# A change to a kernel

A Trainium2 kernel in Tile. Each change is traced through the code before it is run; then its result is given, and at the end why.

## The inputs

From the reference program:

~~~python
D_MODEL = 1024
BATCH = 1
SEQ = 1024
DEPTH = 2
CHUNK = 64
Q_BLOCK = 128
ATTN_WIDTH = D_MODEL // 2
RWKV_WIDTH = D_MODEL - ATTN_WIDTH
ATTN_HEADS = 4
ATTN_HEAD_DIM = ATTN_WIDTH // (2 * ATTN_HEADS)
ROT_DIM = ATTN_HEAD_DIM // 4
ROPE_THETA = 500000.0
SUBLN_EPS = 1e-5
RWKV_HEAD_SIZE = 64
RWKV_HEADS = RWKV_WIDTH // RWKV_HEAD_SIZE
W_LORA = max(32, int(round(1.8 * RWKV_WIDTH ** 0.5 / 32)) * 32)
A_LORA = max(32, int(round(1.8 * RWKV_WIDTH ** 0.5 / 32)) * 32)
G_LORA = max(32, int(round(0.6 * RWKV_WIDTH ** 0.8 / 32)) * 32)
GN_EPS = 64e-5
RWKV_IN = 3 * RWKV_WIDTH + W_LORA + A_LORA + G_LORA
IN_W = 3 * ATTN_WIDTH + RWKV_IN
N_EXPERT_GROUPS = 4
EXPERTS_PER_GROUP = 8
N_EXPERTS = N_EXPERT_GROUPS * EXPERTS_PER_GROUP
TOP_K = 2
D_EXPERT = D_MODEL // 4
ROW_BLOCK = 128
NORM_EPS = 1e-6
kernel_name = "hymba_diffattn_rwkv7_hmoe_adaln"
~~~

The reference program's inputs, by name, type and shape:

~~~text
x: float32 [1, 1024, 1024]
c: float32 [1, 1024]
positions: int32 [1, 1024]
ada_w: float32 [2, 1024, 6144]
ada_b: float32 [2, 6144]
norm1_g: float32 [2, 1024]
norm2_g: float32 [2, 1024]
w_in: float32 [2, 1024, 3232]
w_out: float32 [2, 1024, 1024]
attn_lambda: float32 [2, 4, 64]
attn_subln_g: float32 [2, 128]
rwkv_shift_mu: float32 [2, 1696]
rwkv_w0: float32 [2, 512]
rwkv_w_up: float32 [2, 32, 512]
rwkv_a0: float32 [2, 512]
rwkv_a_up: float32 [2, 32, 512]
rwkv_g_up: float32 [2, 96, 512]
rwkv_k_k: float32 [2, 512]
rwkv_k_a: float32 [2, 512]
rwkv_r_k: float32 [2, 8, 64]
rwkv_lnx_g: float32 [2, 512]
rwkv_lnx_b: float32 [2, 512]
moe_w_group: float32 [2, 1024, 4]
moe_b_group: float32 [2, 4]
moe_w_router: float32 [2, 1024, 32]
moe_b_router: float32 [2, 32]
moe_w_gate: float32 [2, 32, 1024, 256]
moe_w_up: float32 [2, 32, 1024, 256]
moe_w_down: float32 [2, 32, 256, 1024]
final_g: float32 [1024]
~~~

## The kernel

This version passes the check below. Parts that the changes do not touch are left out, as marked.

~~~python
import itertools
import math
from contextlib import ExitStack
import numpy as np
import concourse.bass as bass
import concourse.tile as tile
from concourse import mybir
from concourse._compat import with_exitstack
F32 = mybir.dt.float32
F32R = mybir.dt.float32r
BF16 = mybir.dt.bfloat16
I32 = mybir.dt.int32
AF = mybir.ActivationFunctionType
OP = mybir.AluOpType
AX = mybir.AxisListType
PSUM = bass.MemoryType.PSUM
DRAM = bass.MemoryType.DRAM
T = 1024
D = 1024
NT = 8
NK = 8
L = 2
IN_W = 3232
RW0 = 1536
# ... lines 25 to 31 left out
INV_FREQ = [float(np.float32(500000.0) ** np.float32(-i / 16.0)) for i in range(0, 16, 2)]
class Trunk:
# ... lines 34 to 40 stand in the diff
        return self.tc.tile_pool(**kw)
    def rsqrt(self, pool, x, n, eps, scale, name):
# ... lines 43 to 49 left out
        for _ in range(3):
# ... lines 51 to 54 left out
    def dump(self, name, src):
        if name in self.dbg:
            self.nc.sync.dma_start(self.dbg[name], src)
# ... lines 58 to 131 left out
    def conditioning(self, work, psum):
# ... lines 133 to 135 left out
        pt = psum.tile([128, 8], F32, name="c_ps", tag="aa")
        nc.tensor.transpose(pt, crow, self.ident[0:8, 0:8])
        cc = work.tile([128, 8], F32, name="c_cm")
        nc.vector.tensor_copy(cc, pt)
        th = work.tile([128, 8], F32, name="c_th")
        nc.scalar.activation(th, cc, AF.Tanh, scale=0.5)
        nc.vector.tensor_scalar(th, th, 0.5, 0.5, op0=OP.mult, op1=OP.add)
        nc.vector.tensor_mul(cc, cc, th)
        self.crep = self.cst.tile([128, 8, 32], F32, name="crep")
        nc.vector.tensor_copy(self.crep, cc[:, :, None].to_broadcast([128, 8, 32]))
        for l in range(L):
            self.mrow[l] = self.dram.tile([12, 4, 128], F32, name=f"mrow{l}")
            self.mv[l] = self.cst.tile([128, 16], F32, name=f"mv{l}")
# ... lines 149 to 170 stand in the diff
                pt = psum.tile([128, 128], F32, name="ada_t", tag="aa")
                nc.tensor.transpose(pt, mE, self.ident)
                nc.vector.tensor_copy(self.mv[l][:, 4 * b:4 * b + 4], pt[:, 0:128:32])
            else:
                nc.scalar.dma_start(self.mrow[l][b], mE.rearrange("(j r) n -> j r n", r=32)[:, 0, :])
            yield
    def mod_row(self, l, j):
        return self.mrow[l].rearrange("b j n -> (b j n)")[1024 * j:1024 * j + 1024]
    def params(self, l, work, psum):
# ... lines 180 to 182 left out
        def put(r0, n, src):
            q.dma_start(rows[r0:r0 + n], src.rearrange("(t p) -> t p", p=128))
# ... lines 185 to 196 left out
        ps = psum.tile([128, 42], F32, name="prow_ps", tag="aa")
# ... lines 198 to 215 left out
    def norm1(self, l, tile_of, work, psum):
# ... lines 217 to 221 left out
        for g in range(2):
# ... lines 223 to 239 left out
            for k in range(NK):
                pt = psum.tile([128, 4, 128], F32, name="n1_t", tag="aa")
                for i in range(4):
                    nc.tensor.transpose(pt[:, i, :], xs[i][:, k * 128:(k + 1) * 128], self.ident)
                tmp = work.tile([128, 512], F32, name="n1_tmp", tag="n1_tmp", bufs=2)
                nc.scalar.activation(tmp, pt.rearrange("p a b -> p (a b)"), AF.Identity,
                                     bias=self.mv[l][:, k:k + 1], scale=g1[:, k:k + 1])
                hi, lo = self.hh[k][:, 512 * g:512 * g + 512], self.hl[k][:, 512 * g:512 * g + 512]
                (nc.scalar.copy if k % 2 else nc.vector.tensor_copy)(hi, tmp)
                nc.vector.tensor_tensor(lo, tmp, hi.bitcast(F32), op=OP.subtract)
    def store_h(self):
        for g in range(2):
            for k in range(NK):
                for j, x in enumerate((self.hh[k], self.hl[k])):
                    self.nc.scalar.dma_start(self.hd[4 * g:4 * g + 4, :, j, k, :].rearrange("t p n -> p t n"),
                                           x[:, 512 * g:512 * g + 512].bitcast(F32).rearrange("p (t n) -> p t n", n=128))
    def split_w(self, wp, srcs, n, tag, k0=0, nk=NK, bufs=None, raw=None):
        nc = self.nc
        if raw is None:
            raw = wp.tile([128, nk, n], F32, name=f"{tag}_raw", tag=f"{tag}_raw", bufs=2)
        for off, src in srcs:
            m = src.shape[1]
            nc.sync.dma_start(raw[:, :, off:off + m], src[128 * k0:128 * (k0 + nk)].rearrange("(k p) n -> p k n", p=128))
        hi = wp.tile([128, nk, n], F32R, name=f"{tag}_hi", tag=f"{tag}_hi", bufs=bufs)
        lo = wp.tile([128, nk, n], F32R, name=f"{tag}_lo", tag=f"{tag}_lo", bufs=bufs)
# ... lines 265 to 271 stand in the diff
        for s in range(2):
            sl = slice(512 * s, 512 * s + 512)
            for k in range(NK):
# ... lines 275 to 280 stand in the diff
        nc.scalar.activation(dst, ps[0:rows], AF.Identity, bias=0.0, scale=self.omu[0:rows, m:m + 1])
        nc.vector.scalar_tensor_tensor(dst[:, 1:T], ps[0:rows, 0:T - 1], self.mu[0:rows, m:m + 1], dst[:, 1:T],
                                       op0=OP.mult, op1=OP.add)
    def first_weights(self, l, stack, side):
        w_in = self.a["w_in"][l]
        wp = stack.enter_context(self.pool(name=f"wA{l}", bufs=2, side=side))
        wl1 = self.split_w(wp, [(0, w_in[:, 3136:3232]), (96, w_in[:, 3072:3104])], 128, "wa")
        wl2 = wp.tile([128, NK, 32], F32, name="wa2", bufs=1)
        self.nc.sync.dma_start(wl2, w_in[:, 3104:3136].rearrange("(k p) n -> p k n", p=128))
        wk = self.split_w(wp, [(0, w_in[:, RW0 + 512:RW0 + 640])], 128, "wa")
        self.wA = wp, wl1, wl2, wk
    def rwkv_a(self, l, psum, side, beside):
        nc, a = self.nc, self.a
        w_in = a["w_in"][l]
        with ExitStack() as s:
            rp = s.enter_context(self.pool(name="rA", bufs=1, side=side))
            ep = s.enter_context(self.pool(name="eA", bufs=1, side=side))
            if self.wA is None:
                self.first_weights(l, s, side)
            wp, wl1, wl2, wk = self.wA
# ... lines 301 to 310 stand in the diff
            nc.scalar.activation(self.sg[0:96], l1[0:96], AF.Tanh, scale=0.5)
            nc.vector.tensor_scalar(self.sg[0:96], self.sg[0:96], 0.5, 0.5, op0=OP.mult, op1=OP.add)
            nc.scalar.activation(l1[96:128], l1[96:128], AF.Tanh)
            p2 = psum.tile([128, T], F32, name="pj2", tag="pj")
            for s_ in range(2):
                sl = slice(512 * s_, 512 * s_ + 512)
                for i in range(2):
                    for j, h in enumerate((self.hh, self.hl)):
                        for q in range(4):
                            nc.tensor.matmul(p2[32 * q:32 * q + 32, sl], wl2[:, 2 * q + i, :], h[2 * q + i][:, sl].bitcast(F32),
                                             start=(i == 0 and j == 0), stop=(i == 1 and j == 1), tile_position=(0, 32 * q))
# ... lines 322 to 327 left out
                nc.scalar.dma_start(a_up[32 * q:32 * q + 32], a["rwkv_a_up"][l])
            self.store_h()
# ... lines 330 to 336 stand in the diff
            self.spill = []
            self.bsum = self.lay.tile([128, 4, 8, 2], F32, name="bsum", tag="bsum")
            for hp in range(4):
                krv(hp)
                sp = {n: self.dram.tile(sh, F32, name=f"sp_{n}{hp}", tag=f"sp_{n}{hp}_{l}") for n, sh in (
                    ("z", [128, 3, 2, 8, 128]), ("av", [128, 2, 8, 128]), ("dr", [128, 2, 16, 64]))}
# ... lines 343 to 348 stand in the diff
                if hp == 2:
                    next(sv, None)
    def rwkv_half(self, l, hp, half, rp, ep, psum, krv, l1, l2, w_up, a_up, sp):
        nc = self.nc
        H = 512
        tk = slice(H * half, H * half + H)
        c8 = slice(8 * half, 8 * half + 8)
        def tl(name, shape=None, pool=rp):
            return pool.tile(shape or [128, H], F32, name=name, tag=name)
# ... lines 358 to 360 left out
        avt, z = tl("avt", [128, 2, 4, 128]), tl("z", [128, 3, 2, 4, 128])
        arv, bkb, rk = tl("arv", [128, 4, 8, 64]), tl("bkb", [128, 2, 8, 64]), tl("rk")
        bk, P, u, kk, ta, th = tl("bk", [128, 2, 8, 64]), tl("P"), tl("u"), tl("kk"), tl("ta"), tl("th")
        sq = tl("sq", pool=ep)
        nc.scalar.activation(sq, k, AF.Square, scale=self.k_k[:, hp:hp + 1])
        nb = psum.tile([128, H], F32, name="nb", tag="m2")
        nc.tensor.matmul(nb, self.bd.rearrange("p a b -> p (a b)"), sq, start=True, stop=True)
        nv, nrm = tl("nv", pool=ep), tl("nrm", pool=ep)
# ... lines 369 to 377 left out
        nc.scalar.activation(th, zw, AF.Tanh, bias=self.hw0[:, hp:hp + 1], scale=0.5)
        nc.scalar.activation(ta, za, AF.Tanh, bias=self.ha0[:, hp:hp + 1], scale=0.5)
        nc.vector.tensor_scalar(th, th, 1.0, None, op0=OP.add)
# ... lines 381 to 413 left out
        for src, dst in ((bkb, z[:, 0]), (arv[:, 2:4], avt)):
            for j in range(2):
                x = src[:, j].rearrange("p c t -> p (c t)")
                ps = psum.tile([128, 4, 128], F32, name="tp", tag="aa")
# ... lines 418 to 436 left out
        for hp, blk, ps, rs in blocks():
# ... lines 438 to 442 left out
        tmp = work.tile([128, 32, 32], F32, name="sv_m", tag=tags[2], bufs=1)
# ... lines 444 to 450 left out
        for hp, blk, ps, rs in blocks():
# ... lines 452 to 460 left out
        for hp in range(4):
# ... lines 462 to 479 left out
    def rwkv_front(self, t, pool, psum):
# ... lines 481 to 483 left out
        lo = [slice(64 * p, 64 * p + 32) for p in range(2)]
        up = [slice(64 * p + 32, 64 * p + 64) for p in range(2)]
# ... lines 486 to 491 left out
        ps = psum.tile([128, 8, 32], F32, name="rb_q", tag="rb")
# ... lines 493 to 498 left out
        ps = psum.tile([128, 8, 64], F32, name="rb_x", tag="rb")
# ... lines 500 to 504 left out
        ps = psum.tile([128, 8, 32], F32, name="rb_t", tag="rb")
# ... lines 506 to 522 left out
        for par in range(2):
            ps = psum.tile([128, 4, 2, 64], F32, name="rb_m", tag="rb")
            for i in range(4):
                for h in range(2):
                    o = slice(64 * h, 64 * h + 64)
                    nc.tensor.matmul(ps[o, i], w[rows[par], 2 * i + h, :], zz[rows[par], :, 0, i, o], start=True, stop=True,
                                     tile_position=(64 * par, 64 * h))
# ... lines 530 to 533 left out
        for par in range(2):
            ps = psum.tile([128, 4, 64], F32, name="rb_g", tag="rb")
            for i in range(4):
                for j in range(2):
                    for h in range(2):
                        o = slice(64 * h, 64 * h + 64)
                        nc.tensor.matmul(ps[o, i], zz[rows[par], 0, j, i, o], e[rows[par], 3 - 2 * j, i, o], start=(j == 0), stop=(j == 1),
                                         tile_position=(64 * par, 64 * h))
            nc.scalar.copy(ggp[:, par], ps)
            yield
    def rwkv_back(self, hp, half, t, pool, psum):
# ... lines 545 to 566 left out
        ps = psum.tile([128, 4, 128], F32, name="rb_y", tag="rb")
        for i in range(4):
            for h in range(2):
                n = slice(64 * h, 64 * h + 64)
                for j in range(3):
                    for par in range(2):
                        o = slice(64 * par, 64 * par + 64)
                        if j == 0:
                            nc.tensor.matmul(ps[o, i, n], mr[:, 1, 2 * i + par, :], sb[:, 2 * i + par, n], start=True, stop=False,
                                             tile_position=(0, 64 * par))
                        else:
                            nc.tensor.matmul(ps[o, i, n], zz[o, 1, j - 1, i, n], e[o, 5 - 2 * j, i, n], start=False, stop=(j == 2),
                                             tile_position=(64 * par, 64 * par))
        nc.scalar.copy(y, ps)
        yield
# ... lines 582 to 591 left out
        cs = slice(128 * hp, 128 * hp + 128)
        bo = e[:, 1]
        bs = self.bsum[:, hp, 4 * half:4 * half + 4].rearrange("p t h -> p (t h)").unsqueeze(2).to_broadcast([128, 8, 64])
# ... lines 595 to 599 left out
        ps = psum.tile([128, 4, 128], F32, name="rb_gt", tag="rb")
        for i in range(4):
            tl = 4 * half + i
            nc.tensor.matmul(ps[:, i, :], self.sg[0:96, 128 * tl:128 * tl + 128], self.g_up[:, cs], start=True, stop=True)
        nc.vector.tensor_mul(y, y, ps)
        nc.sync.dma_start(self.ad[half][:, :, 512 + 128 * hp:640 + 128 * hp], y)
        yield
    def rwkv_b(self, l, pool, psum):
        nc = self.nc
        self.states = pool.tile([128, 9, 128], F32, name="b_sb")
        nc.gpsimd.memset(self.states, 0.0)
        units = [(hp, half) for hp in range(4) for half in range(2)]
        tiles = {0: self.rwkv_load(l, *units[0], pool)}
        back = iter(())
        for u in range(len(units) + 1):
            if u + 1 < len(units):
                tiles[u + 1] = self.rwkv_load(l, *units[u + 1], pool)
            front = self.rwkv_front(tiles[u], pool, psum) if u < len(units) else iter(())
            live = [back, front]
            while live:
# ... lines 620 to 624 left out
                if live:
                    yield
            if u < len(units):
                back = self.rwkv_back(*units[u], tiles.pop(u), pool, psum)
    def attn_consts(self, l, work, tmp):
        nc, a = self.nc, self.a
        li = lambda_init_of(l)
        tmp = tmp.tile([128, T], F32, name="lam_v", tag="at_wt", bufs=1)
# ... lines 633 to 645 left out
    def qkv(self, l, h, pool, small, keep, psum, spare=None):
        nc = self.nc
        w_in = self.a["w_in"][l]
        raw = [None] * 4
        if spare is not None:
            raw[2:] = [spare.tile([128, T], F32, name=f"wb_raw{q}", tag=f"at_p{q}")[:, 0:768].rearrange("p (k n) -> p k n", k=2) for q in range(2)]
# ... lines 652 to 658 left out
        for t in range(NT):
# ... lines 660 to 665 left out
            for k in range(NK):
                hi, lo = w[k // 2]
# ... lines 668 to 705 left out
        qs, ks, kl, _ = self.stacks[h]
        mx = pool.tile([128, 2, 2], F32, name="at_mx", tag="at_mx")
# ... lines 708 to 767 left out
    def attn_finish(self, pend, pool, psum, st):
# ... lines 769 to 774 left out
        if t % 4 == 3:
# ... lines 776 to 778 left out
            (nc.gpsimd if h == 3 else nc.sync).dma_start(self.ad[t // 4][:, :, 128 * h:128 * h + 128], hs["o"])
    def late_params(self, l, work):
        nc, a = self.nc, self.a
        self.lnx = work.tile([128, 2, 512], F32, name="lnx", tag="lnx")
        nc.scalar.dma_start(self.lnx[:, 0, :], a["rwkv_lnx_g"][l].partition_broadcast(128))
        nc.scalar.dma_start(self.lnx[:, 1, :], a["rwkv_lnx_b"][l].partition_broadcast(128))
        self.g_up = work.tile([96, 512], F32, name="g_up", tag="g_up")
        nc.scalar.dma_start(self.g_up, a["rwkv_g_up"][l])
    def out_proj(self, l, x_src, pool, psum, side, wside, early):
        nc, a = self.nc, self.a
        w_out = a["w_out"][l]
        with ExitStack() as s:
            wp = s.enter_context(self.pool(name="wO", bufs=8, side=wside))
            tp = s.enter_context(self.pool(name="tO", bufs=2, side=side))
            bc = s.enter_context(self.pool(name="bcO", bufs=1, side=side))
            w = {}
            for half in range(2):
                for q in range(4):
                    w[half, q] = self.split_w(wp, [(0, w_out[:, 512 * half:512 * half + 512])], 512, "wo", k0=2 * q, nk=2)
            gt1, sh2, g2 = (bc.tile([128, D], F32, name=n) for n in ("gt1", "sh2", "g2"))
            wr, br = bc.tile([128, NK, 36], F32, name="wr"), bc.tile([128, 36], F32, name="br")
            def vectors():
                for m, j in ((gt1, 2), (g2, 4), (sh2, 3)):
                    nc.gpsimd.dma_start(m, self.mod_row(l, j).partition_broadcast(128))
                n2 = tp.tile([128, D], F32, name="n2g", tag="n2_j", bufs=1)
                nc.sync.dma_start(n2, a["norm2_g"][l].partition_broadcast(128))
                nc.vector.scalar_tensor_tensor(g2, g2, 1.0, n2, op0=OP.add, op1=OP.mult)
                nc.sync.dma_start(wr[:, :, 0:4], a["moe_w_group"][l].rearrange("(k p) n -> p k n", p=128))
                nc.sync.dma_start(wr[:, :, 4:36], a["moe_w_router"][l].rearrange("(k p) n -> p k n", p=128))
                nc.sync.dma_start(br[:, 0:4], a["moe_b_group"][l].partition_broadcast(128))
                nc.sync.dma_start(br[:, 4:36], a["moe_b_router"][l].partition_broadcast(128))
            st = {}
            def begin(t):
                mt = tp.tile([128, D], F32, name="mt", tag="mt")
                nc.sync.dma_start(mt, self.ad[t // 4][:, t % 4, :])
                pt = psum.tile([128, 8, 128], F32, name="mT_ps", tag="mT")
                for k in range(NK):
                    nc.tensor.transpose(pt[:, k, :], mt[:, 128 * k:128 * k + 128], self.ident)
                hi = tp.tile([128, 8, 128], F32R, name="mT_hi", tag="mT_hi")
                lo = tp.tile([128, 8, 128], F32R, name="mT_lo", tag="mT_lo")
                nc.scalar.copy(hi, pt)
                nc.vector.tensor_tensor(lo, pt, hi.bitcast(F32), op=OP.subtract)
                st[t] = (hi, lo)
            def product(t):
                nc.sync.dma_start(self.xm[:, t, :], x_src(t))
                hi, lo = st[t]
                po = psum.tile([128, D], F32, name="po", tag="po", bufs=2)
                for half in range(2):
                    for k in range(NK):
                        whi, wlo = w[half, k // 2]
                        o = po[:, 512 * half:512 * half + 512]
                        nc.tensor.matmul(o, hi[:, k, :], whi[:, k % 2, :], start=(k == 0), stop=False)
# ... lines 831 to 833 left out
            def finish(t):
                po = st.pop(t)
                xm = self.xm[:, t, :]
                junk = tp.tile([128, D], F32, name="n2_j", tag="n2_j", bufs=1)
                nc.vector.tensor_tensor(junk, po, gt1, op=OP.mult)
                nc.vector.tensor_add(xm, xm, junk)
                ss = tp.tile([128, 1], F32, name="n2_ss", tag="n2_ss")
                nc.scalar.activation(junk, xm, AF.Square, accum_out=ss)
                rs = self.rsqrt(tp, ss, 1, NORM_EPS, 1.0 / D, "n2")
                h2 = tp.tile([128, D], F32, name="h2", tag="h2")
                nc.vector.scalar_tensor_tensor(h2, xm, rs, g2, op0=OP.mult, op1=OP.mult)
                (nc.vector if t == NT - 1 else nc.gpsimd).tensor_tensor(h2, h2, sh2, op=OP.add)
                nc.gpsimd.dma_start(self.h2d[128 * t:128 * t + 128, :], h2)
                pl = psum.tile([128, 36], F32, name="pl", tag="pl")
                h2T = tp.tile([128, 8, 128], F32, name="h2T", tag="h2T")
                for g in range(2):
                    pt = psum.tile([128, 4, 128], F32, name="h2T_ps", tag="h2T")
                    for k in range(4):
                        nc.tensor.transpose(pt[:, k, :], h2[:, 512 * g + 128 * k:512 * g + 128 * k + 128], self.ident)
                    nc.scalar.copy(h2T[:, 4 * g:4 * g + 4, :], pt)
                for k in range(NK):
                    nc.tensor.matmul(pl, h2T[:, k, :], wr[:, k, :], start=(k == 0), stop=(k == NK - 1))
                nc.vector.tensor_add(self.lg[:, t, :], pl, br)
            self.route_init(pool)
            for step in range(NT + 2):
                if step < NT:
                    begin(step)
                if 0 <= step - 1 < NT:
                    product(step - 1)
                if 0 <= step - 2 < NT:
                    finish(step - 2)
                    if step % 2:
                        if step >= 5:
                            self.route_rank(step - 5, tp, psum)
                        self.route_select(step - 3, tp)
                if step == 1:
                    vectors()
                if step == 2:
                    early()
            self.route_rank(6, tp, psum)
# ... lines 874 to 877 left out
            self.route_tables(self.R["tab"], slice(0, 32), tp)
    def route_init(self, keep):
        nc = self.nc
        def tl(name, shape, dt=F32):
            return keep.tile(shape, dt, name="r_" + name)
        R = self.R = {n: tl(n, sh) for n, sh in (
# ... lines 884 to 891 left out
    def route_select(self, t, w):
        nc, R = self.nc, self.R
        tt = slice(t, t + 2)
        def tl(name, n):
            return w.tile([128, 2, n], F32, name="r_" + name, tag="r_" + name, bufs=1)
# ... lines 897 to 926 left out
    def route_rank(self, t, w, psum):
# ... lines 928 to 936 left out
        tmp = w.tile([128, 2, 2, 32], F32, name="r_tmp", tag="r_tmp", bufs=1)
# ... lines 938 to 944 left out
        for j, n in enumerate(("code", "wt")):
# ... lines 946 to 958 left out
        nc.vector.tensor_single_scalar(self.idx_g[:, dst], self.idx_s[:, dst], 1, op=OP.arith_shift_right)
        nc.vector.tensor_copy(self.wsl[:, dst], tab[:, n:2 * n])
# ... lines 961 to 967 stand in the diff
        nb_i = tl("nb_i", [128, 32], I32)
        nc.vector.tensor_scalar(nb_i, cnt, 127.0, None, op0=OP.add)
        nc.vector.tensor_single_scalar(nb_i, nb_i, 7, op=OP.arith_shift_right)
        nb = tl("nb", [128, 32])
        nc.vector.tensor_copy(nb, nb_i)
        nc.vector.tensor_scalar(nb, nb, -1.0, 0.0, op0=OP.add, op1=OP.max)
        oe = tl("oe", [128, 32])
        nc.vector.tensor_tensor_scan(oe, ones[:, 0:32], nb, 0.0, op0=OP.mult, op1=OP.add)
# ... lines 976 to 983 stand in the diff
        nc.vector.tensor_tensor(in1, in1, io[0:1, None, 0:32].to_broadcast([1, 15, 32]), op=OP.mult)
        ebf = tl("ebf", [1, 16])
# ... lines 986 to 992 stand in the diff
        nc.vector.tensor_reduce(os2, tmp, axis=AX.X, op=OP.add)
        rk = R["rk"].rearrange("p t c -> p (t c)").unsqueeze(2)
        bi = tl("bi", [128, 16, 1], I32)
        nc.vector.tensor_copy(bi, rk)
        nc.vector.tensor_single_scalar(bi, bi, 7, op=OP.arith_shift_right)
        bf = tl("bf", [128, 16, 1])
        nc.vector.tensor_copy(bf, bi)
        rm = tl("rm", [128, 16, 1])
        nc.vector.scalar_tensor_tensor(rm, bf, -128.0, rk, op0=OP.mult, op1=OP.add)
        ov = tl("ov", [128, 16, 1])
# ... lines 1003 to 1011 stand in the diff
        pv = psum.tile([128, 32], F32, name="ro_pv", tag="ro")
        for i in range(16):
            orr = w.tile([128, 128], F32, name="ro_or", tag="ro_or", bufs=2)
# ... lines 1015 to 1063 stand in the diff
                hT = xp.tile([128, 2, 128], F32, name="hT", tag="hT")
                nc.vector.tensor_copy(hT, pt)
# ... lines 1066 to 1109 stand in the diff
        nc.sync.dma_start(y, self.yd.rearrange("(t c) d -> t c d", c=2)[128 * t:128 * t + 128])
        xm = self.xm[:, t, :]
# ... lines 1112 to 1114 left out
    def final(self, pool):
        nc = self.nc
        fg = pool.tile([128, D], F32, name="fg", bufs=1)
        nc.scalar.dma_start(fg, self.a["final_g"].partition_broadcast(128))
        for t in range(NT):
            xm = self.sum_of(t, pool)
            o = pool.tile([128, D], F32, name="f_o", tag="f_o", bufs=3)
            ss = pool.tile([128, 1], F32, name="f_ss", tag="f_ss", bufs=2)
            nc.scalar.activation(o, xm, AF.Square, accum_out=ss)
            rs = self.rsqrt(pool, ss, 1, NORM_EPS, 1.0 / D, "fin")
            nc.vector.scalar_tensor_tensor(o, xm, rs, fg, op0=OP.mult, op1=OP.mult)
            nc.scalar.dma_start(self.out[0, 128 * t:128 * t + 128, :], o)
    def tables(self, work, psum):
        self.clear_tinv(work)
        yield
# ... lines 1130 to 1134 left out
    def layer(self, l, x_src):
        nc = self.nc
        here, there = (("left", "right"), ("right", "left"))[l % 2]
        self.use_params(l)
        self.h2d = self.dram.tile([T, D], F32, name=f"h2d{l}")
        self.yd = self.dram.tile([2 * T, D], F32, name=f"yd{l}")
        self.ad = [self.dram.tile([128, 4, D], F32, name=f"ad{l}{g}") for g in range(2)]
        psum = self.psum
        with ExitStack() as s:
            more = iter(())
            if l == 0:
                wpool = s.enter_context(self.pool(name="adaw", bufs=3, side=here))
                work = s.enter_context(self.pool(name="adax", bufs=1, side=here))
                more = itertools.chain(self.tables(work, psum), self.modulation(0, range(4, 12), wpool, work, psum, 2),
                                       *(self.modulation(j, range(12), wpool, work, psum, 2) for j in range(1, L)))
            def beside(n):
                for _ in range(n):
                    next(more, None)
            self.rwkv_a(l, psum, here, beside)
            for _ in more:
                pass
        self.stack.close()
        self.mix(l, here, there)
        sx = ExitStack()
        mx = sx.enter_context(self.pool(name=f"xm{l}", bufs=1, side=here))
        self.xm = mx.tile([128, 8, D], F32, name="xm")
        self.lg = mx.tile([128, 8, 36], F32, name="lg")
# ... lines 1162 to 1178 stand in the diff
            def tile_of(t):
                return self.sum_of(t, self.norm_pool)
            self.start(l + 1, there, tile_of)
# ... lines 1182 to 1184 left out
        with ExitStack() as s:
            self.final(s.enter_context(self.pool(name="fin", bufs=1)))
# ... lines 1187 to 1189 left out
    def mix(self, l, here, there):
        with ExitStack() as s:
            ps_rw = s.enter_context(self.pool(name=f"psR{l}", bufs=2, space=PSUM))
            psum = s.enter_context(self.pool(name=f"psB{l}", bufs=2, space=PSUM))
            qp = s.enter_context(self.pool(name=f"qkv{l}", bufs=1, side=there))
            qsm = s.enter_context(self.pool(name=f"qsm{l}", bufs=1, side=there))
            stk = [s.enter_context(self.pool(name=f"stk{l}{i}", bufs=1, side=there)) for i in range(2)]
            atp = s.enter_context(self.pool(name=f"at{l}", bufs=2, side=here))
            work = s.enter_context(self.pool(name=f"b{l}", bufs=1, side=here))
# ... lines 1199 to 1207 left out
            def beside(n):
                for _ in range(n):
                    next(rw, None)
# ... lines 1211 to 1223 left out
    def start(self, l, side, tile_of, before=None):
        self.stack = ExitStack()
        self.big = self.stack.enter_context(self.pool(name=f"big{l}", bufs=1, side=side))
        self.psum = self.stack.enter_context(self.pool(name=f"psA{l}", bufs=2, space=PSUM))
# ... lines 1228 to 1259 left out
        x_src = lambda t: self.a["x"][0, 128 * t:128 * t + 128, :]
# ... lines 1261 to 1283 left out
~~~

## The check

Each version is built for the chip and then run in the instruction-level simulator with its race detector on. The run must end, and the outputs must be finite and agree with the reference within bounds. A version can fail by a data race, a semaphore race, a deadlock, NaN or inf, wrong values, a read of memory that it has not written, or a refusal by the build. The simulator fills memory that was never written with NaN and refuses most reads of bytes that still belong to an earlier tile. Tile gives a tile its slot at its first write; tiles of one tag take their slots in the order in which the code first writes them, while other ready work may be reordered; a deadlock over slots is found when the kernel is built.

## Change 1, to the kernel above

~~~diff
--- before.py
+++ after.py
@@ -34,7 +34,7 @@
     def __init__(self, ctx, tc, a, out, dbg=None, layers=L):
         self.layers = layers
         self.ctx, self.tc, self.nc, self.a, self.out, self.dbg = ctx, tc, tc.nc, a, out, dbg or {}
-    RW_STEPS = (1, 2, 2, 3, 4)
+    RW_STEPS = (1, 2, 2, 4, 4)
     def pool(self, **kw):
         if kw.get("space") is not DRAM:
             kw["reuse_waits"] = "tile"
@@ -149,22 +149,22 @@
     def modulation(self, l, blocks, wpool, work, psum, nk):
         nc, a = self.nc, self.a
         for b in blocks:
-            ws = []
-            for q in range(8 // nk):
-                w = wpool.tile([128, nk, 512], F32, name="ada_w", tag="ada_w")
-                src = a["ada_w"][l][128 * nk * q:128 * nk * (q + 1), b * 512:(b + 1) * 512]
-                nc.sync.dma_start(w, src.rearrange("(k p) n -> p k n", p=128))
-                ws.append(w)
             if b % 4 == 0:
                 bias = work.tile([128, 4, 128], F32, name="ada_bias", tag="ada_bias")
                 src = a["ada_b"][l][512 * b:512 * b + 2048].rearrange("(b j n) -> j b n", j=4, n=128)
                 for j in range(4):
                     nc.gpsimd.dma_start(bias[32 * j:32 * j + 32], src[j].partition_broadcast(32))
             ps = psum.tile([128, 128], F32, name="ada_ps", tag="aa")
-            for k in range(8):
-                for j in range(4):
-                    nc.tensor.matmul(ps[32 * j:32 * j + 32, :], self.crep[:, k, :], ws[k // nk][:, k % nk, j * 128:(j + 1) * 128],
-                                     start=(k == 0), stop=(k == 7), tile_position=(0, 32 * j))
+            for q in range(8 // nk):
+                if q:
+                    yield
+                w = wpool.tile([128, nk, 512], F32, name="ada_w", tag="ada_w")
+                src = a["ada_w"][l][128 * nk * q:128 * nk * (q + 1), b * 512:(b + 1) * 512]
+                nc.sync.dma_start(w, src.rearrange("(k p) n -> p k n", p=128))
+                for i in range(nk):
+                    for j in range(4):
+                        nc.tensor.matmul(ps[32 * j:32 * j + 32, :], self.crep[:, nk * q + i, :], w[:, i, j * 128:(j + 1) * 128],
+                                         start=(q + i == 0), stop=(q == 8 // nk - 1 and i == nk - 1), tile_position=(0, 32 * j))
             mE = work.tile([128, 128], F32, name="modE", tag="modE", bufs=2)
             nc.vector.tensor_add(mE, ps, bias[:, b % 4, :])
             if b < 4:
@@ -265,7 +265,7 @@
         nc.vector.tensor_copy(hi, raw)
         nc.gpsimd.tensor_tensor(lo, raw, hi.bitcast(F32), op=OP.subtract)
         return hi, lo
-    def proj_cm(self, w, psum):
+    def proj_cm(self, w, psum, beside):
         nc = self.nc
         hi, lo = w
         ps = psum.tile([128, T], F32, name="pj", tag="pj")
@@ -275,6 +275,8 @@
                 nc.tensor.matmul(ps[:, sl], hi[:, k, :], self.hh[k][:, sl], start=(k == 0), stop=False)
                 nc.tensor.matmul(ps[:, sl], hi[:, k, :], self.hl[k][:, sl], start=False, stop=False)
                 nc.tensor.matmul(ps[:, sl], lo[:, k, :], self.hh[k][:, sl], start=False, stop=(k == NK - 1))
+                if k % 3 == 0:
+                    beside(1)
         return ps
     def shift_mix(self, dst, ps, m, rows=128):
         nc = self.nc
@@ -301,10 +303,8 @@
             self.wA = None
             self.scan_constants(rp)
             def wtile(c0):
-                w = self.split_w(wp, [(0, w_in[:, c0:c0 + 128])], 128, "wa")
-                beside(4)
-                return w
-            p1 = self.proj_cm(wl1, psum)
+                return self.split_w(wp, [(0, w_in[:, c0:c0 + 128])], 128, "wa")
+            p1 = self.proj_cm(wl1, psum, beside)
             l1 = ep.tile([128, T], F32, name="l1")
             self.shift_mix(l1, p1, 12)
             self.sg = self.lay.tile([128, T], F32, name="sg", tag="sg")
@@ -330,7 +330,7 @@
             proj = {}
             def krv(hp):
                 for i, (c0, m) in enumerate(((512, 4), (0, 0), (1024, 8))):
-                    ps = self.proj_cm(wk if hp == i == 0 else wtile(RW0 + c0 + 128 * hp), psum)
+                    ps = self.proj_cm(wk if hp == i == 0 else wtile(RW0 + c0 + 128 * hp), psum, beside)
                     x = rp.tile([128, T], F32, name=("kT", "rT", "vT")[i], bufs=1)
                     self.shift_mix(x, ps, m + hp)
                     proj[hp, i] = x
@@ -343,6 +343,7 @@
                 self.spill.append(sp)
                 for half in range(2):
                     self.rwkv_half(l, hp, half, rp, ep, psum, [proj[hp, i] for i in range(3)], l1, l2, w_up, a_up, sp)
+                    beside(3)
                 if hp == 1:
                     sv = self.solve(l, 0, ep, ("sv_n", "sv_t", "sv_m"), nc.vector)
                     next(sv)
@@ -961,7 +962,7 @@
     def route_overflow(self, w, psum):
         nc, R = self.nc, self.R
         def tl(name, shape, dt=F32):
-            return w.tile(shape, dt, name="ro_" + name)
+            return w.tile(shape, dt, name="ro_" + name, bufs=1)
         io, ones = R["io"], R["ones"]
         cnt = psum.tile([128, 32], F32, name="r_cnt", tag="ro")
         nc.tensor.matmul(cnt, ones, R["acc"][:, 8, :], start=True, stop=True)
@@ -976,8 +977,8 @@
         os_ = tl("os", [128, 32])
         nc.vector.tensor_sub(os_, oe, nb)
         b15 = io[0:1, 0:15].unsqueeze(2).to_broadcast([1, 15, 32])
-        in1 = tl("in1", [1, 15, 32])
-        in2 = tl("in2", [1, 15, 32])
+        big = [w.tile([128, 1024], F32, name="ro_big", tag="ro") for _ in range(2)]
+        in1, in2 = (x[0:1, 0:480].rearrange("p (b e) -> p b e", e=32) for x in big)
         nc.vector.tensor_tensor(in1, os_[0:1, None, :].to_broadcast([1, 15, 32]), b15, op=OP.is_le)
         nc.vector.tensor_tensor(in2, oe[0:1, None, :].to_broadcast([1, 15, 32]), b15, op=OP.is_gt)
         nc.vector.tensor_mul(in1, in1, in2)
@@ -986,7 +987,7 @@
         nc.vector.tensor_reduce(ebf[:, 1:16].unsqueeze(2), in1, axis=AX.X, op=OP.add)
         nc.vector.tensor_copy(ebf[:, 0:1], oe[0:1, 31:32])
         nc.vector.tensor_copy(self.ovf, ebf)
-        tmp = tl("tmp", [128, 16, 32])
+        tmp = big[0][:, 512:1024].rearrange("p (t e) -> p t e", e=32)
         os2 = tl("os2", [128, 16, 1])
         oh = R["oh"].rearrange("p t c e -> p (t c) e")
         nc.vector.tensor_tensor(tmp, oh, os_[:, None, :].to_broadcast([128, 16, 32]), op=OP.mult)
@@ -1003,9 +1004,9 @@
         nc.vector.tensor_scalar(ov, bf, 0.0, -1000.0, op0=OP.is_equal, op1=OP.mult)
         nc.vector.scalar_tensor_tensor(bf, bf, -1.0, os2, op0=OP.add, op1=OP.add)
         nc.vector.tensor_add(bf, bf, ov)
-        o1 = tl("o1", [128, 16, 16])
+        o1 = big[0][:, 512:768].rearrange("p (t b) -> p t b", b=16)
         nc.vector.tensor_tensor(o1, io[:, None, 0:16].to_broadcast([128, 16, 16]), bf.to_broadcast([128, 16, 16]), op=OP.is_equal)
-        oc = tl("oc", [128, 16, 2, 16])
+        oc = big[1][:, 512:1024].rearrange("p (t j b) -> p t j b", j=2, b=16)
         for j, n in enumerate(("code", "wt")):
             x = R[n].rearrange("p t c -> p (t c)").unsqueeze(2).to_broadcast([128, 16, 16])
             nc.vector.tensor_tensor(oc[:, :, j, :], o1, x, op=OP.mult)
@@ -1015,49 +1016,83 @@
             nc.vector.tensor_scalar(orr, io, rm[:, i, :], None, op0=OP.is_equal)
             nc.tensor.matmul(pv, orr, oc[:, i].rearrange("p a b -> p (a b)"), start=(i == 0), stop=(i == 15))
         self.route_tables(pv, slice(32, 48), w)
-    def weight_tiles(self, wp):
-        return wp.tile([128, NK, 512], F32, name="w_gu", tag="w_gu"), wp.tile([128, 2, D], F32, name="w_d", tag="w_d")
-    def expert_weights(self, l, e, tiles):
-        nc = self.nc
-        ix = e if isinstance(e, int) else bass.ds(e, 1)
-        def src(n):
-            w = self.a[n][l, ix]
-            return (w if isinstance(e, int) else w[0]).rearrange("(k p) n -> p k n", p=128)
-        g, d = tiles
-        nc.sync.dma_start(g[:, :, 0:256], src("moe_w_gate"))
-        nc.sync.dma_start(g[:, :, 256:512], src("moe_w_up"))
-        nc.sync.dma_start(d, src("moe_w_down"))
-        return tiles
-    def moe(self, l, wp, w0, side, psum):
+    def first_tiles(self, wp):
+        self.raw = [wp.tile([128, 4, 512], F32, name=f"w_gu{i}") for i in range(2)]
+        self.wd = [wp.tile([128, 2, D], F32, name="w_d0")]
+    def more_tiles(self, wp):
+        self.parts = [[wp.tile([128, 4, 512], F32R, name=f"w_{n}{i}") for n in ("lo", "hi")] for i in (2, 1, 0)][::-1]
+        self.raw += [wp.tile([128, 4, 512], F32, name=f"w_gu{i}") for i in range(2, 5)]
+        self.wd += [wp.tile([128, 2, D], F32, name=f"w_d{i}") for i in range(1, 3)]
+    def expert_source(self, l, e, n):
+        w = self.a[n][l, e if isinstance(e, int) else bass.ds(e, 1)]
+        return (w if isinstance(e, int) else w[0]).rearrange("(k p) n -> p k n", p=128)
+    def load_gu(self, l, i, e):
+        for half in range(2):
+            g = self.raw[(2 * i + half) % 5]
+            for j, n in enumerate(("moe_w_gate", "moe_w_up")):
+                self.nc.sync.dma_start(g[:, :, 256 * j:256 * j + 256], self.expert_source(l, e, n)[:, 4 * half:4 * half + 4])
+    def load_d(self, l, i, e):
+        self.nc.sync.dma_start(self.wd[i % 3], self.expert_source(l, e, "moe_w_down"))
+    def split_expert(self, i):
+        nc = self.nc
+        for half in range(2):
+            raw = self.raw[(2 * i + half) % 5]
+            lo, hi = self.parts[(2 * i + half) % 3]
+            nc.scalar.copy(hi, raw)
+            nc.vector.tensor_tensor(lo, raw, hi.bitcast(F32), op=OP.subtract)
+    def moe(self, l, side, psum):
         nc, tc = self.nc, self.tc
         with ExitStack() as s:
             xp = s.enter_context(self.pool(name="xE", bufs=2, side=side))
             gt2 = xp.tile([128, D], F32, name="gt2", bufs=1)
-            nc.scalar.dma_start(gt2, self.mod_row(l, 5).partition_broadcast(128))
-            xg = [xp.tile([128, D], F32, name=f"xg{i}", bufs=1) for i in range(3)]
+            xg = [xp.tile([128, D], F32, name=f"xg{i}", bufs=1) for i in range(2)]
             for x in xg:
                 nc.gpsimd.memset(x, 0.0)
             scat = []
             def gather(e):
-                nc.gpsimd.indirect_dma_start(out=xg[e % 3], out_offset=None, in_=self.h2d,
+                nc.gpsimd.indirect_dma_start(out=xg[e % 2], out_offset=None, in_=self.h2d,
                                              in_offset=bass.IndirectOffsetOnAxis(ap=self.idx_g[:, e:e + 1], axis=0),
                                              bounds_check=T - 1, oob_is_err=False)
-            def up(e, w):
-                x = xg[e % 3]
+            def transposed(e):
+                x = xg[e % 2]
                 pt = psum.tile([128, 8, 128], F32, name="xT_ps", tag="xT", bufs=1)
                 for k in range(NK):
                     nc.tensor.transpose(pt[:, k, :], x[:, 128 * k:128 * k + 128], self.ident)
-                xT = xp.tile([128, 8, 128], F32, name="xT", tag="xT")
-                nc.scalar.copy(xT, pt)
-                ph = psum.tile([128, 512], F32, name="h_ps", tag="h", bufs=2)
-                for k in range(NK):
-                    nc.tensor.matmul(ph, xT[:, k, :], w[0][:, k, :], start=(k == 0), stop=(k == NK - 1))
+                return pt
+            def prepare(e):
+                pt = transposed(e)
+                hi = xp.tile([128, 8, 128], F32R, name="xT_hi", tag="xT_hi")
+                lo = xp.tile([128, 8, 128], F32R, name="xT_lo", tag="xT_lo")
+                nc.scalar.copy(hi, pt)
+                nc.vector.tensor_tensor(lo, pt, hi.bitcast(F32), op=OP.subtract)
+                return hi, lo
+            def hidden(ph):
                 th = xp.tile([128, 256], F32, name="th", tag="th")
                 nc.scalar.activation(th, ph[:, 0:256], AF.Tanh, scale=0.5)
                 nc.vector.scalar_tensor_tensor(th, th, 1.0, ph[:, 0:256], op0=OP.add, op1=OP.mult)
                 nc.vector.tensor_mul(th, th, ph[:, 256:512])
                 return th
-            def down(e, w, th):
+            def up(e, x):
+                hi, lo = x
+                ph = psum.tile([128, 512], F32, name="h_ps", tag="h", bufs=2)
+                for k in range(NK):
+                    wlo, whi = self.parts[(2 * e + k // 4) % 3]
+                    nc.tensor.matmul(ph, hi[:, k, :], whi[:, k % 4, :], start=(k == 0), stop=False)
+                    nc.tensor.matmul(ph, lo[:, k, :], whi[:, k % 4, :], start=False, stop=False)
+                    nc.tensor.matmul(ph, hi[:, k, :], wlo[:, k % 4, :], start=False, stop=(k == NK - 1))
+                return hidden(ph)
+            def prepare_late(e):
+                pt = transposed(e)
+                x = xp.tile([128, 8, 128], F32, name="xT", tag="ro")
+                nc.scalar.copy(x, pt)
+                return x
+            def up_late(e, x):
+                ph = psum.tile([128, 512], F32, name="h_ps", tag="h", bufs=2)
+                for k in range(NK):
+                    nc.tensor.matmul(ph, x[:, k, :], self.raw[(2 * e + k // 4) % 5][:, k % 4, :], start=(k == 0), stop=(k == NK - 1))
+                return hidden(ph)
+            def down(e, th):
+                w = self.wd[e % 3]
                 pt = psum.tile([128, 2, 128], F32, name="hT_ps", tag="hT", bufs=1)
                 for k in range(2):
                     nc.tensor.transpose(pt[:, k, :], th[:, 128 * k:128 * k + 128], self.ident)
@@ -1066,44 +1101,54 @@
                 po = psum.tile([128, D], F32, name="y_ps", tag="y", bufs=1)
                 for half in range(2):
                     for k in range(2):
-                        nc.tensor.matmul(po[:, 512 * half:512 * half + 512], hT[:, k, :], w[1][:, k, 512 * half:512 * half + 512],
+                        nc.tensor.matmul(po[:, 512 * half:512 * half + 512], hT[:, k, :], w[:, k, 512 * half:512 * half + 512],
                                          start=(k == 0), stop=(k == 1))
-                yo = xp.tile([128, D], F32, name="yo", tag="yo")
+                yo = xp.tile([128, D], F32, name="yo", tag="yo", bufs=1)
                 nc.vector.scalar_tensor_tensor(yo, po, self.wsl[:, e:e + 1], gt2, op0=OP.mult, op1=OP.mult)
                 st = nc.gpsimd.indirect_dma_start(out=self.yd, out_offset=bass.IndirectOffsetOnAxis(ap=self.idx_s[:, e:e + 1], axis=0),
                                                   in_=yo, in_offset=None, bounds_check=2 * T - 1, oob_is_err=False)
                 for o in scat:
                     tc.declare_no_dep(st.ins, o.ins, reason="every slot holds another row")
                 scat.append(st)
-            prev = None
             gather(0)
             gather(1)
+            self.split_expert(0)
+            self.load_gu(l, 2, 2)
+            nc.sync.dma_start(gt2, self.mod_row(l, 5).partition_broadcast(128))
+            x, prev = prepare(0), None
             for e in range(32):
-                if e >= len(w0):
-                    w0.append(self.expert_weights(l, e, w0[0] if e % 4 == 0 else self.weight_tiles(wp)))
-                w = w0[e]
-                if e + 2 < 32:
-                    gather(e + 2)
-                th = up(e, w)
+                th = up(e, x)
+                if e + 1 < 32:
+                    self.split_expert(e + 1)
+                    if e + 2 < 32:
+                        gather(e + 2)
+                    x = prepare(e + 1)
+                if e + 3 < 32:
+                    self.load_gu(l, e + 3, e + 3)
                 if prev is not None:
                     down(*prev)
-                prev = (e, w, th)
+                prev = (e, th)
+                if e + 2 < 32:
+                    self.load_d(l, e + 2, e + 2)
                 if e == 2:
                     self.route_overflow(xp, psum)
             def overflow(b):
+                gather(32 + b)
                 eb = nc.sync.value_load(self.ovf[0:1, b + 1:b + 2], min_val=0, max_val=31)
-                self.expert_weights(l, eb, ow[b % 2])
-                gather(32 + b)
-            ow = [w0[0], self.weight_tiles(wp)]
+                self.load_gu(l, 32 + b, eb)
+                self.load_d(l, 32 + b, eb)
             overflow(0)
             down(*prev)
+            x = prepare_late(32)
             n = nc.values_load(self.ovf[0:1, 0:1], min_val=0, max_val=15)
             with ExitStack() as ifs:
                 for b in range(15):
                     ifs.enter_context(tc.If(n > b))
                     if b + 1 < 15:
                         overflow(b + 1)
-                    down(32 + b, ow[b % 2], up(32 + b, ow[b % 2]))
+                    down(32 + b, up_late(32 + b, x))
+                    if b + 1 < 15:
+                        x = prepare_late(33 + b)
     def sum_of(self, t, pool):
         nc = self.nc
         y = pool.tile([128, 2, D], F32, name="cy", tag="cy", bufs=4)
@@ -1162,17 +1207,18 @@
         if l == 0 and "mixed" in self.dbg:
             [nc.sync.dma_start(self.dbg["mixed"][:, 4 * g:4 * g + 4], self.ad[g]) for g in range(2)]
         se = ExitStack()
-        w0 = [self.weight_tiles(se.enter_context(self.pool(name=f"wF{l}", bufs=1, side=here)))]
+        self.first_tiles(se.enter_context(self.pool(name=f"wF{l}", bufs=1, side=here)))
         with ExitStack() as s:
             psum = s.enter_context(self.pool(name=f"psC{l}", bufs=1, space=PSUM))
-            self.out_proj(l, x_src, mx, psum, here, there, lambda: self.expert_weights(l, 0, w0[0]))
+            self.out_proj(l, x_src, mx, psum, here, there, lambda: (self.load_gu(l, 0, 0), self.load_d(l, 0, 0)))
         if l == 0:
             self.dump("xm", self.xm)
         with ExitStack() as s:
             psum = s.enter_context(self.pool(name=f"psE{l}", bufs=1, space=PSUM))
-            wp = s.enter_context(self.pool(name=f"wE{l}", bufs=3, side=there))
-            w0 += [self.expert_weights(l, e, self.weight_tiles(wp)) for e in range(1, 4)]
-            self.moe(l, wp, w0, here, psum)
+            self.more_tiles(s.enter_context(self.pool(name=f"wE{l}", bufs=1, side=there)))
+            self.load_gu(l, 1, 1)
+            self.load_d(l, 1, 1)
+            self.moe(l, here, psum)
         se.close()
         if l + 1 < self.layers:
             x1d = self.dram.tile([T, D], F32, name=f"x1d{l}")
~~~

### Trace

1. Hunks in order.
- `RW_STEPS`: one count 3 becomes 4; its use is left out.
- `modulation`: the weight DMA moves inside the matmul loop, with a `yield` between q steps while `ps` (tag "aa", `psA` bufs=2) is open.
- `proj_cm`: calls `beside(1)` at k = 0, 3, 6; `wtile` loses `beside(4)`; `beside(3)` follows each `rwkv_half`.
- `route_overflow`: `tl` gets bufs=1; `in1`, `in2`, `tmp`, `o1`, `oc` become views of two [128,1024] tiles, SBUF tag "ro".
- Expert weights: static tiles `raw` (5), `parts` (3 pairs, F32R), `wd` (3); `xg` 3 becomes 2; hi/lo matmuls; `yo` bufs=1; `prepare_late` shares tag "ro"; `gt2` DMA moves to the sync queue.
- `layer`: pools `wF`, `wE` hold the new tiles.

2. Accumulation in `modulation`. nk=2, q=0..3; `start` at q=i=0 for each j, each j its own quadrant; `stop` at q=3, i=1; `crep` index 2q+i covers 0..7. The `proj_cm` matmuls in between write "pj" tiles, other banks. The sums match the old loop. `ada_w` has 3 slots and each tile's readers directly follow its load.

3. Count of steps. Each block now takes 4 `next` calls; 8+12 = 20 blocks give 80, plus T calls for `tables` (two or more; lines left out). `proj_cm` gives 3×2 = 6 calls. `p1`: 6. Each hp: 18 in `krv`, then 3 and 3. Totals: 24 before the first `rwkv_half(0,0)`, 27 before half 1, 30+18 = 48 before hp 1, then 51, 72, 75, 96, 99; end 102 ≥ 80+T for small T.

4. Is `ada_ps` open while `rwkv_half` allocates "aa"? Modulation calls made before each half of hp 0 to 2: 24−T, 27−T, 48−T, 51−T, 72−T, 75−T. A block is closed only at a multiple of 4. 24−T and 27−T differ by 3, so at most one is a multiple of 4: for any T (modulation started) some half runs with `ps` open. In that half `ps = psum.tile([128, 4, 128], F32, name="tp", tag="aa")` runs 2×2 = 4 times.

5. Does this cycle? Slots A, B. `ada_ps` holds A from its first matmul. tp0 takes B; tp1 needs a free slot. A frees only after `tensor_add(mE, ps, ...)`, later in the code; B frees after tp0's evacuation, which depends on tp0 alone. If a slot comes from the free pool, tp1..tp3 rotate through B, and the remaining `ada_ps` matmuls are ready work needing no new "aa" slot: their `ada_w` slots free when earlier matmuls finish. Either route progresses: the remaining matmuls write a tile that already has its slot, and may be reordered ahead. The `ada_t` tile is only used for b<4, outside this range. No cycle follows from the printed lines.

6. `raw` rotation, index (2i+half)%5. Expert 0: 0,1; expert 1: 2,3; expert 2: 4,0; expert 3: 1,2; expert 4: 3,4. `load_gu(l,2,2)` overwrites raw 0 after `split_expert(0)`. Trip e=0: `split_expert(1)` reads 2,3, then `load_gu(3)` writes 1,2; expert 2 in 4,0 is untouched. Trip e: split(e+1) reads 2e+2, 2e+3; load(e+3) writes 2e+6≡2e+1, 2e+7≡2e+2; pending e+2 holds 2e+4, 2e+5. Disjoint. e=28 loads 31 (2,3); e=30 splits it.

7. `parts`, index %3. `up(e)` reads 2e, 2e+1; `split_expert(e+1)` afterwards writes 2e+2, 2e+3≡2e, after `up(e)` in program order, and Tile tracks the WAR. Order `[lo, hi]` matches both unpackings. Products hi·whi, lo·whi, hi·wlo, 512 columns, one bank; operands both F32R, written by `nc.scalar.copy` and `tensor_tensor` with one PSUM input at most, the second input an SBUF bitcast starting at partition 0.

8. `wd`, %3. Loads 0 and 1 come first. Trip e: `down(e-1)` reads (e−1)%3, then `load_d(e+2)` writes (e+2)%3, the same slot, after the read. e=0 writes wd2. e=29 loads 31 into wd1. `overflow(0)` loads 32 into wd2 (expert 29, finished at e=30), then `down(31)` reads wd1. In If b: load 33+b into (33+b)%3, down reads (32+b)%3; distinct.

9. `xg`, %2. Trip e: `gather(e+2)` writes xg[e%2], whose `prepare(e)` was traced earlier; `prepare(e+1)` reads the other. Last gather 31 at e=29, `prepare(31)` at e=30. `gather(32)` into xg0, then `prepare_late(32)`. In If b: `gather(33+b)`, later `prepare_late(33+b)`. `idx_g[:, 32:48]` is written by `route_tables` at e==2. The memsets cover skipped rows. `xT_hi/lo` bufs=2 suffice: one read, one written.

10. Overflow `raw`: 32 uses 4,0; 33 uses 1,2; 34 uses 3,4, loaded in If 1, where `up_late(33)` reads 1,2 and 32 is done. Holds throughout.

11. Views of `big`. `in1`, `in2` use columns 0:480 of partition 0; `tmp` 512:1024 of big0 is reduced to `os2` before `o1` overwrites 512:768; `oc` sits in big1. Every view is written before its read. big0 and big1 take both "ro" slots of `xE`; big0 frees after the `oc` products and big1 after the `pv` loop.

12. `x` across If blocks. x32 is written outside, read in If 0. x33 is written at the end of If 0 and read in the nested If 1, entered through `ifs.enter_context`, so it executes only after If 0's body. Two slots: x(33+b) needs the slot of x(31+b), whose last reader lies in If b−1, the enclosing block; x(32+b) is read in If b. x33 takes the second slot while x32 lives, x34 in If 1 needs x32's slot. If release waited for the nest's end, the third tile would find no slot, yet `if` order alone gives reads finished before reuse.

13. SBUF in `moe`, KiB per partition. wF 16+8 = 24 (same as before). wE 48+24+16 = 88 (before 72). xE: gt2 4, xg 8, xT_hi/lo 16, th 2, hT 2, yo 4, ro 8, small tiles about 2: 46; before: 4+12+8+2+2+8 plus route tiles about 20 = 56. Net +6. `xm` 32 and `lg` 1.1 bring 191; constants and routing tiles are left out, so the total cannot be formed against about 208. PSUM: xT 2, h 2, hT 1, y 2, ro 1 = 8 banks, unchanged.

14. `gt2` is loaded before trip 0 and first read in `down(0)` at e=1; `mrow` is complete, since `for _ in more` drains modulation.

15. Weighing. Indices, values and banks close on printed lines. The riskiest new accesses are the "ro" tile handed across nested Ifs, closed by `prepare_late(33 + b)` following `up_late(32 + b, x)`, and the open `ada_ps` during "tp" allocation, which has a free route. SBUF room stays unformed. The forecast is a pass, with a build deadlock or refusal as the residual risk.

Verdict before the run: it passes the check (chance of passing: 60 in 100).

### Result

The version deadlocked.

~~~text
DeadlockException: Deadlock detected!
Tile xT_12441 (needed by I-12386, BassTileConditionalBlock from kernel.py::1144) is waiting for a slot of tag 'ro' of pool 'xE' (bufs=2); all of that tag's slots are held by xT_12313, xT_12384.
If the tiles on a line above must be live at the same time, raise bufs= for their tag or give some of them another tag.
  line 1326, in kernel: with tile.TileContext(nc, schedule_with_timeline_sim=True) as tc:
~~~

## Trying a fix

Step 12 named this fault conditionally, then dismissed it. The message bears it out: with `bufs=2`, xT_12313 and xT_12384 are likely x32 and x33, both read in blocks nested deeper than their writes, and xT_12441 is x34. Only two rewritten tiles need slots; no third is required.

~~~diff
--- before.py
+++ after.py
@@ -1082,7 +1082,10 @@
                     nc.tensor.matmul(ph, hi[:, k, :], wlo[:, k % 4, :], start=False, stop=(k == NK - 1))
                 return hidden(ph)
+            late = []
             def prepare_late(e):
                 pt = transposed(e)
-                x = xp.tile([128, 8, 128], F32, name="xT", tag="ro")
+                if e < 34:
+                    late.append(xp.tile([128, 8, 128], F32, name="xT", tag="ro"))
+                x = late[e % 2]
                 nc.scalar.copy(x, pt)
                 return x
~~~

Experts 32 and 33 create `late[0]` and `late[1]`, the two allocations that already found slots; experts 34 to 46 rewrite them by parity. Each rewrite follows `up_late`, which read the same tile one level further out, and Tile tracks that dependency, as it does for `xg`, `raw` and `wd`. No space is added. The remaining risk is a fault hidden behind the build error, such as a race or wrong values in the simulator; it weighs less than the closed count. Chance of passing: 82 in 100.

The patched version passed the check.

The run confirms that two rewritten `xT` tiles remove the slot deadlock; the patched version was not run on a chip. The patch cures the fault for the check. Experts 32 to 46 still alternate between two buffers, so the copy ahead into the next block stays, and no part of the change is given up. The hunks of change 1 passed together; none was tested alone.

## Why change 1 failed

Tile schedules an `If` as one unit, so a tile made outside a block and read inside it stays held until that block ends. The rule is read from the message, in which the waiter is a `BassTileConditionalBlock`. Before the change, `xT` was made and read inside one `up` call, in one block, before the next nested `If` opened, so no tile of that tag crossed a block's edge.

On a chip. The build stops while the instructions are being ordered, so no program exists and nothing reaches a chip.

The trace in hindsight. Step 12 reached the fault and dismissed it: "yet `if` order alone gives reads finished before reuse". It took a slot to be free at the last read in program order, even when the tile was made outside the block that reads it. Step 15 then called the access "closed by `prepare_late(33 + b)` following `up_late(32 + b, x)`". That order protects the data; it frees no slot.

The code showed the cycle. The `ExitStack` keeps every `If` open until the loop ends, so If 0 contains If 1. Step 12's "it executes only after If 0's body" is therefore false: If 1 runs inside that body. Step 12 itself noted that the last reader lies in "the enclosing block", which cannot end before If 1 has its tile.

The recounted indices and sums of steps 3, 6 to 10 and 13 hold. The patched version keeps the open `ada_ps` of steps 4 and 5 and passes, which bears out step 5's conclusion that no deadlock follows there. One reason that step 5 gives is false: it puts `ada_t` "outside this range", but `self.modulation(j, range(12), wpool, work, psum, 2)` runs the blocks with `b < 4` for layer 1. Each `ada_t` is first written after the `tensor_add` that reads `ps`, so `ada_ps` does not have to stay open for it.

To carry over. When a pool tile is made outside a `tc.If` and read inside it, count it as held until that block closes. Add the largest number of tiles of that tag made inside that must be held at once: if the total exceeds `bufs`, the build deadlocks.
